# A change to a kernel

A Trainium2 kernel in raw Bass. Each change is traced through the code before it is run; then its result is given, and at the end why.

## The inputs

From the reference program:

~~~python
D_MODEL = 1024
BATCH = 1
SEQ = 2048
DEPTH = 1
CHUNK = 64
N_META = 16
HEAD_DIM = 64
N_Q_HEADS = 16
N_KV_HEADS = 2
Q_PER_KV = N_Q_HEADS // N_KV_HEADS
ATTN_WIDTH = N_Q_HEADS * HEAD_DIM
KV_WIDTH = N_KV_HEADS * HEAD_DIM
WINDOW = 128
WINDOW_CHUNKS = WINDOW // CHUNK
ROT_DIM = HEAD_DIM // 4
ROPE_THETA = 500000.0
POOL_WINDOWS = (2, 4, 8, 16)
N_POOL_GROUPS = len(POOL_WINDOWS)
POOL_WIDTH = D_MODEL
POOL_GROUP_DIM = POOL_WIDTH // N_POOL_GROUPS
MIX_WIDTH = ATTN_WIDTH + POOL_WIDTH
SPLIT_SIZES = (ATTN_WIDTH, KV_WIDTH, KV_WIDTH, ATTN_WIDTH, POOL_WIDTH, POOL_WIDTH)
IN_WIDTH = sum(SPLIT_SIZES)
SPLIT_POINTS = tuple(int(s) for s in np.cumsum(SPLIT_SIZES)[:-1])
EPS = 1e-6
NEG_INF = -1e30
kernel_name = "hymba_swa_sink_pool_hybrid"
_drawn_inputs = setup_inputs
def setup_inputs(seed: int = 0) -> dict:
    key = jax.random.key(seed)
    ks = jax.random.split(key, 9)
    f32 = jnp.float32
    x = jax.random.normal(ks[0], (BATCH, SEQ, D_MODEL), f32)
    meta_tokens = jax.random.normal(ks[1], (N_META, D_MODEL), f32)
    norm_gain = 1.0 + 0.02 * jax.random.normal(ks[2], (DEPTH, D_MODEL), f32)
    w_in = jax.random.normal(ks[3], (DEPTH, D_MODEL, IN_WIDTH), f32) * (D_MODEL ** -0.5)
    attn_sinks = jax.random.normal(ks[4], (DEPTH, N_Q_HEADS), f32)
    w_pool = jax.random.normal(ks[5], (DEPTH, N_POOL_GROUPS, POOL_GROUP_DIM, POOL_GROUP_DIM), f32) * (POOL_GROUP_DIM ** -0.5)
    pool_scale = 1.0 + 0.1 * jax.random.normal(ks[6], (DEPTH, POOL_WIDTH), f32)
    w_out = jax.random.normal(ks[7], (DEPTH, MIX_WIDTH, D_MODEL), f32) * (MIX_WIDTH ** -0.5)
    final_norm_gain = 1.0 + 0.02 * jax.random.normal(ks[8], (D_MODEL,), f32)
    return {"x": x, "meta_tokens": meta_tokens, "norm_gain": norm_gain, "w_in": w_in,
            "attn_sinks": attn_sinks, "w_pool": w_pool, "pool_scale": pool_scale,
            "w_out": w_out, "final_norm_gain": final_norm_gain}
def setup_inputs(seed=0):
    import zlib
    import numpy as np
    out = dict(_drawn_inputs(seed))
    spreads = {}
    factors = {'meta_tokens': 2.77, 'norm_gain': 5.472, 'attn_sinks': 8.0, 'final_norm_gain': 2.996}
    for name, (base, spread) in spreads.items():
        noise = np.random.default_rng([zlib.crc32(name.encode()), seed]).standard_normal(out[name].shape)
        drawn = base * np.exp(spread * noise) if base else spread * noise
        out[name] = jnp.asarray(drawn.astype(out[name].dtype))
    for name, factor in factors.items():
        out[name] = (out[name] * factor).astype(out[name].dtype)
    return out
~~~

## The kernel

This version passes the check below. Parts that the changes do not touch are left out, as marked.

~~~python
from contextlib import ExitStack
import numpy as np
import concourse.bass as bass
from concourse import mybir
F32 = mybir.dt.float32
F32R = mybir.dt.float32r
ACT = mybir.ActivationFunctionType
ALU = mybir.AluOpType
AXX = mybir.AxisListType.X
P = 128
D = 1024
KT = D // P
SEQ = 2048
META = 16
CH = 64
HD = 64
HALVES = 2
TOK = SEQ // HALVES
NTT = TOK // P
NCH = TOK // CH
TB = 512
NTB = TOK // TB
HT = 8
PT = 8
NG = 4
KEYS = META + 2 * CH
# ... lines 27 to 32 stand in the diff
GROUP_BLOCKS = 6
B_BLOCKS = NG * GROUP_BLOCKS
C_STEPS = HT + PT
TG = 2
TPG = NTT // TG
C_BLOCKS = TG * C_STEPS
BLOCKS = A_TILES + B_BLOCKS + C_BLOCKS
USES = A_TILES + B_BLOCKS
FREES = HT + 4 * NG
def build(nc, x, meta, wa, wb, wp, wo, gain_n, gain_f, consts, ident_d, rot, rot_meta, out):
    ctx = ExitStack()
    with ctx:
# ... lines 45 to 49 left out
        def place(name, shape, dt=F32):
            size = 4 * int(np.prod(shape[1:]))
            offset = cursor[0]
            cursor[0] += (size + 31) // 32 * 32
            return at(offset, name, shape, dt), offset
        zh, zh_at = place("zh", [P, NTT, KT, P], F32R)
        zl, zl_at = place("zl", [P, NTT, KT, P], F32R)
        rows_in = [at(offset + 4 * TPG * D, name, [P, TPG, D]) for name, offset in (("rows0", zh_at), ("rows1", zl_at))]
        gates, g_at = place("gates", [P, HT, TOK])
        rows = [rows_in[0], at(g_at, "rows1_out", [P, TPG, D])]
        meta_rows = at(g_at, "meta_rows", [META, D])
# ... lines 61 to 68 stand in the diff
        sin_t = at(pool_at + 4096, "sin_t", [P, TOK])
        gainn = at(pool_at + 8192, "gainn", [P, D])
        swapped = at(pool_at + 12288, "swapped", [P, TOK])
        junk = at(pool_at + 12288, "junk", [P, D])
        r_at = cursor[0]
        pth, pth_at = place("pth", [P, 2, TB], F32R)
        ptl, _ = place("ptl", [P, 2, TB], F32R)
        probs = at(pth_at, "probs", [P, 4, 2 * KEYS])
        ptm, _ = place("ptm", [P, TB], F32R)
        qh, _ = place("qh", [P, HT * CH], F32R)
        ql, _ = place("ql", [P, HT * CH], F32R)
        kmask, _ = place("kmask", [P, 2, CH])
        km, _ = place("km", [P, META])
        kms, _ = place("kms", [P, META])
# ... lines 83 to 88 stand in the diff
        ubuf, u_at = place("ubuf", [P, PRE + TOK])
        rotsrc = at(u_at, "rotsrc", [P, TOK])
        gsh = at(u_at, "gsh", [P, 2, TB], F32R)
        wsum, wsum_at = place("wsum", [P, META + TOK])
        gsl = at(wsum_at, "gsl", [P, 2, TB], F32R)
        vtok, vtok_at = place("vtok", [P, NTT, P])
        gainf = at(vtok_at, "gainf", [P, D])
        kh, _ = place("kh", [P, 2, KPITCH], F32R)
        kl, _ = place("kl", [P, 2, KPITCH], F32R)
        vh, _ = place("vh", [P, 4, HD], F32R)
        vl, _ = place("vl", [P, 4, HD], F32R)
        vmeta, _ = place("vmeta", [P, P], F32R)
        ident, _ = place("ident", [P, P])
        halo, _ = place("halo", [P, PT, META])
        zm, _ = place("zm", [P, KT, 2, META], F32R)
        cst, _ = place("cst", [P, 32])
        rotm, _ = place("rotm", [P, 2, META])
# ... lines 106 to 113 stand in the diff
        ssq, std, rstd = small[:, 0:4], small[:, 4:8], small[:, 8:12]
        epst = small[:, 12:13]
        nsinks = stat[:, 64:72]
        ps = ctx.enter_context(nc.psum_tensor("ps", [P, 8, TB], F32))
        OB, SPARE, PB = 4, 5, (6, 7)
        def sem(name):
            return ctx.enter_context(nc.semaphore(name))
        ident_in = sem("ident_in")
        const_in = sem("const_in")
        meta_in = sem("meta_in")
        gn_first, gn_in = sem("gn_first"), sem("gn_in")
        gf_in = sem("gf_in")
        rot_tab = sem("rot_tab")
        x_first = [sem(f"x_first{i}") for i in range(4)]
        x_in = [sem(f"x_in{i}") for i in range(4)]
        res_in = sem("res_in")
        w_in = [sem(f"w_in{i}") for i in range(2)]
        out_last = sem("out_last")
        out_done = [sem(f"out_done{i}") for i in range(TG)]
        zm_step = sem("zm_step")
        z_ssq, z_std, z_rstd, z_norm, z_t, z_hi, z_lo = (sem("z_" + n) for n in ("ssq", "std", "rstd", "norm", "t", "hi", "lo"))
        w_hi, w_lo, c_used = sem("w_hi"), sem("w_lo"), sem("c_used")
        pb_done = [sem(f"pb_done{i}") for i in range(2)]
        pb_free = [sem(f"pb_free{i}") for i in range(2)]
# ... lines 138 to 144 stand in the diff
        d_sum, d_rcp, p_ready, t_done = sem("d_sum"), sem("d_rcp"), sem("p_ready"), sem("t_done")
        pt_hi, pt_lo = sem("pt_hi"), sem("pt_lo")
        o_done, o_gate = sem("o_done"), sem("o_gate")
        qs_hi, qs_lo, ks_m, ks_hi, qs_ready = sem("qs_hi"), sem("qs_lo"), sem("ks_m"), sem("ks_hi"), sem("qs_ready")
        vw_hi, vw_lo = sem("vw_hi"), sem("vw_lo")
        u_in, u_sum, u_pool, u_hi, u_lo, u_halo = (sem("u_" + n) for n in ("in", "sum", "pool", "hi", "lo", "halo"))
        gs_hi, gs_lo, gs_first = sem("gs_hi"), sem("gs_lo"), sem("gs_first")
        c_done, h_add = sem("c_done"), sem("h_add")
        f_ssq, f_std, f_rstd, f_out = sem("f_ssq"), sem("f_std"), sem("f_rstd"), sem("f_out")
        zero_r = sem("zero_r")
        eps_r = sem("eps_r")
        psc_r = sem("psc_r")
        def block_a(h, a):
            return BLOCKS * h + a
        def block_b(h, g, r):
            return BLOCKS * h + A_TILES + GROUP_BLOCKS * g + r
# ... lines 161 to 189 left out
        def size_b(r):
            return SMALL if r >= 4 else 1024
        block = ctx.enter_context(nc.Block())
        @block.sync
        def _(sp):
# ... lines 195 to 205 left out
            for h in range(HALVES):
# ... lines 207 to 212 left out
                with sp.Fori(0, NG) as g:
                    for r in range(4):
                        load(block_b(h, g, r), r % 2, wb[g, r])
                    for r in range(2):
                        load(block_b(h, g, 4 + r), r, wp[g, r], SMALL)
                for tg in range(TG):
                    with sp.Fori(0, C_STEPS // 2) as i:
                        for slot in range(2):
                            load(block_c(h, tg, 2 * i + slot), slot, wo[2 * i + slot])
            for t in range(TPG):
                sp.wait_ge(f_out, NTT * (HALVES - 1) + TPG + t + 1)
                sp.dma_start(out[HALVES - 1, TPG + t], rows[1][:, t, :]).then_inc(out_last, 16)
            sp.wait_ge(out_last, 16 * TPG)
# ... lines 226 to 236 stand in the diff
            def load_tables(h):
                gp.dma_start(cos_t[:, :], rot[h, 0]).then_inc(rot_tab, 16)
                gp.dma_start(sin_t[:, :], rot[h, 1]).then_inc(rot_tab, 16)
            def store_rows(h, tg):
                with pool.Fori(0, TPG) as t:
                    pool.wait_ge(f_out, NTT * h + TPG * tg + t + 1)
                    gp.dma_start(out[h, TPG * tg + t], rows[tg][:, t, :]).then_inc(out_done[tg], 16)
            for h in range(HALVES):
                for t in range(4, NTT):
                    pool.wait_ge(z_t, NTT * h + t - 4 + 1)
                    gp.dma_start(xr[:, t - 4, :], x[h, t]).then_inc(x_in[t - 4], 16)
                if h == 0:
                    load_tables(0)
                else:
                    store_rows(h - 1, TG - 1)
                pool.wait_ge(rot_tab, 32 * (h + 1))
                if h == 0:
                    pool.wait_ge(const_in, 32)
                def times_cos(r):
                    settle(pool)
                    pool.wait_ge(rot_sw, r + 1)
                    gp.tensor_tensor(rotsrc[:, :], rotsrc[:, :], cos_t[:, :], ALU.mult).then_inc(rot_cos, 1)
                times_cos((1 + HT) * h)
                if h == 0:
                    pool.wait_ge(km_sw, 1)
                    gp.tensor_tensor(km[:, :], km[:, :], rotm[:, 0, :], ALU.mult).then_inc(km_chain, 1)
                    gp.tensor_tensor(kms[:, :], kms[:, :], rotm[:, 1, :], ALU.mult).then_inc(km_chain, 1)
                    pool.wait_ge(km_chain, 2)
                    gp.tensor_tensor(km[:, :], km[:, :], kms[:, :], ALU.add).then_inc(km_chain, 1)
                    pool.wait_ge(km_chain, 3)
                    pool.wait_ge(zero_r, 1)
                    pool.wait_ge(s_done, 1)
                    for kv in range(2):
                        gp.tensor_tensor(kmm[:, kv, :], km[:, :], cst[:, kv:kv + 1].to_broadcast([P, META]), ALU.mult).then_inc(km_chain, 1)
                    pool.wait_ge(km_chain, 5)
                    gp.tensor_copy(kh[:, 0, META0:KPITCH].rearrange("p (k t) -> p k t", t=META), kmm[:, :, :]).then_inc(km_chain, 1)
                    pool.wait_ge(km_chain, 6)
                    gp.tensor_tensor(kl[:, 0, META0:KPITCH].rearrange("p (k t) -> p k t", t=META), kmm[:, :, :],
                                     kh[:, 0, META0:KPITCH].bitcast(F32).rearrange("p (k t) -> p k t", t=META), ALU.subtract).then_inc(km_done, 1)
                    pool.wait_ge(m_ev, 2)
                    for kv in range(2):
                        last = gp.tensor_tensor(vmm[:, META * kv:META * kv + META], vm[:, :], cst[:, kv:kv + 1].to_broadcast([P, META]), ALU.mult)
                    last.then_inc(vmm_r, 1)
                with pool.Fori(0, HT) as j:
                    times_cos((1 + HT) * h + 1 + j)
                pool.wait_ge(rot_done, (1 + HT) * (h + 1))
                gp.memset(ubuf[:, 0:PRE - META], 0.0).then_inc(u_halo, 1)
                with pool.Fori(0, NCH // 2) as pair:
                    for slot in range(2):
                        n = NCH * h + 2 * pair + slot
# ... lines 287 to 290 left out
                        gp.tensor_tensor(kmask[:, :, :], qk[:, c, 0:1, :].to_broadcast([P, 2, CH]),
                                         cst[:, 0:2].unsqueeze(2).to_broadcast([P, 2, CH]), ALU.mult).then_inc(ks_m, 1)
                        gp.tensor_copy(qh[:, :].rearrange("p (j t) -> p j t", t=CH), qk[:, c, 1:1 + HT, :]).then_inc(qs_hi, 1)
                        settle(pool)
                        pool.wait_ge(ks_m, n + 1)
                        gp.tensor_copy(kh[:, :, keys], kmask[:, :, :]).then_inc(ks_hi, 1)
                        settle(pool)
                        pool.wait_ge(qs_hi, n + 1)
                        gp.tensor_tensor(ql[:, :].rearrange("p (j t) -> p j t", t=CH), qk[:, c, 1:1 + HT, :],
                                         qh[:, :].bitcast(F32).rearrange("p (j t) -> p j t", t=CH), ALU.subtract).then_inc(qs_lo, 1)
# ... lines 301 to 326 left out
        def _(act):
            sc = nc.scalar
            def split_hi(h, pos, slot, size=1024):
# ... lines 330 to 336 left out
                sc.activation(wh[:, slot, 0:size], wraw[:, slot, 0:size], ACT.Copy).then_inc(w_hi, 1)
            def square(src, junk, acc):
                return sc.activation(junk, src, ACT.Square, scale=1.0 / 32.0, accum_out=acc)
            def z_head(h, t):
                if h == 0 and t < 4:
                    act.wait_ge(x_first[t], 16)
                else:
                    act.wait_ge(x_in[t % 4], 16 * (2 * h + t // 4))
                square(xr[:, t % 4, :], junk[:, :], ssq[:, t % 4:t % 4 + 1]).then_inc(z_ssq, 1)
                act.wait_ge(z_ssq, NTT * h + t + 1)
                sc.activation(std[:, t % 4:t % 4 + 1], ssq[:, t % 4:t % 4 + 1], ACT.Sqrt, bias=epst).then_inc(z_std, 1)
            def z_tail(h, t):
                act.wait_ge(z_t, NTT * h + t + 1)
                sc.activation(zh[:, t, :, :].rearrange("p k t -> p (k t)"),
                              ps[:, z_bank(t):z_bank(t) + 2, :].rearrange("p b n -> p (b n)"), ACT.Copy).then_inc(z_hi, 1)
            def final_stats(h, t, spill=junk[:, :]):
                k = NTT * h + t
                act.wait_ge(h_add, k + 1)
# ... lines 355 to 360 stand in the diff
                    sc.activation(f_sd[:, 3:4], epst, ACT.Sqrt)
                    z_head(0, 0)
# ... lines 363 to 379 stand in the diff
                def to_rotary(h, a, r):
                    for tb in range(NTB):
                        act.wait_ge(pb_done[tb], use_a(h, a) + 1)
                        if tb == 0:
                            act.wait_ge(rot_done, r)
                        i = sc.activation(rotsrc[:, tb * TB:tb * TB + TB], ps[:, PB[tb], :], ACT.Copy)
                        i.then_inc(rot_in, 1)
                def copy_v(h, tb):
                    act.wait_ge(pb_done[1], use_a(h, 0) + tb + 1)
                    sc.activation(wsum[:, tb * TB:tb * TB + TB], ps[:, PB[1], :], ACT.Copy).then_inc(v_in, 1)
                def copy_k(h, tb):
                    act.wait_ge(pb_done[0], use_a(h, 0) + tb + 1)
                    sc.activation(rotsrc[:, tb * TB:tb * TB + TB], ps[:, PB[0], :], ACT.Copy).then_inc(rot_in, 1)
                z_head(h, 4)
                z_head(h, 5)
                split_hi(h, 1, 1)
# ... lines 396 to 401 stand in the diff
                    z_tail(h, t)
# ... lines 403 to 413 stand in the diff
                        final_stats(h - 1, t, ps[:, 2:4, :].rearrange("p b n -> p (b n)"))
                    act.wait_ge(f_out, NTT * h)
                act.wait_ge(v_t, h + 1)
                sc.activation(vtok[:, :, :].rearrange("p m f -> p (m f)"), ps[:, 0:2, :].rearrange("p b n -> p (b n)"), ACT.Copy).then_inc(v_tok, 1)
                if h == 0:
                    act.wait_ge(vm_t, 1)
                    sc.activation(vmeta[0:32, :], ps[0:32, SPARE, 0:P], ACT.Copy)
                    sc.activation(vmeta[32:64, :], ps[0:32, SPARE, 0:P], ACT.Copy).then_inc(vm_hi, 1)
                def tanh(use, tb):
                    act.wait_ge(pb_done[tb], use + 1)
                    sc.activation(wsum[:, tb * TB:tb * TB + TB], ps[:, PB[tb], :], ACT.Tanh, scale=0.5).then_inc(tanh_r, 1)
# ... lines 425 to 430 left out
                with act.Fori(0, NG) as g:
                    for sub in range(4):
# ... lines 433 to 441 left out
                        sc.activation(esink, sarg, ACT.Exp).then_inc(s_exp, 1)
                        if sub in (1, 2):
                            ut = PT * h + 2 * g + sub - 1
                            act.wait_ge(u_pool, ut + 1)
                            sc.activation(plh[:, sub - 1, :], wsum[:, META:META + TOK], ACT.Copy).then_inc(u_hi, 1)
                        def copy_out(tb):
                            if sub < 2:
                                act.wait_ge(pb_done[tb], use_b(h, g, sub) + 1)
                                if tb == 0:
                                    act.wait_ge(u_halo, (1 + PT) * h + 1 + 2 * g + sub + h)
                                sc.activation(ubuf[:, PRE + tb * TB:PRE + tb * TB + TB], ps[:, PB[tb], :], ACT.Copy).then_inc(u_in, 1)
                            else:
                                if sub == 2 and tb == 0:
# ... lines 455 to 460 stand in the diff
                        sc.activation(vh[lo_p:hi_p, 0:4:3, :], vtok[lo_p:hi_p, 2 * g + sub // 2, :].rearrange("p (k d) -> p k d", k=2),
                                      ACT.Copy).then_inc(vw_hi, 1)
                        act.wait_ge(t_done, n + 1)
                        for kv in range(2):
                            sc.activation(pth[:, kv, :], ps[:, kv, :], ACT.Copy).then_inc(pt_hi, 1)
                        sc.activation(ptm[0:32, :], ps[0:32, 2, :], ACT.Copy).then_inc(pt_hi, 1)
                        sc.activation(ptm[64:96, :], ps[0:32, 2, :], ACT.Copy).then_inc(pt_hi, 1)
# ... lines 468 to 470 left out
                def gated_hi(tg, e, slot):
                    slot_free_c(act, h, tg, e)
                    sc.activation(gsh[:, slot, :], gates[:, e, tg * TB:tg * TB + TB], ACT.Copy).then_inc(gs_hi, 1)
                act.wait_ge(o_gate, NCH * h + NCH // TG + CREDIT)
                sc.activation(gsh[:, 0, :], gates[:, 0, 0:TB], ACT.Copy).then_inc(gs_hi, 1)
# ... lines 476 to 478 left out
                for tg in range(TG):
                    last_group = h + 1 == HALVES and tg + 1 == TG
# ... lines 481 to 502 left out
        def _(dve):
            ve = nc.vector
            def split_lo(b, slot, size=1024):
                dve.wait_ge(w_hi, b + 1)
                ve.tensor_tensor(wl[:, slot, 0:size], wraw[:, slot, 0:size], wh[:, slot, 0:size].bitcast(F32), ALU.subtract).then_inc(w_lo, 1)
# ... lines 508 to 512 left out
            def z_head(h, t):
                i = t % 4
                dve.wait_ge(z_std, NTT * h + t + 1)
                ve.reciprocal(rstd[:, i:i + 1], std[:, i:i + 1]).then_inc(z_rstd, 1)
                dve.wait_ge(z_rstd, NTT * h + t + 1)
                ve.scalar_tensor_tensor(xr[:, i, :], xr[:, i, :], rstd[:, i:i + 1], gainn[:, :], ALU.mult, ALU.mult).then_inc(z_norm, 1)
            def z_tail(h, t):
                dve.wait_ge(z_hi, NTT * h + t + 1)
                ve.tensor_tensor(zl[:, t, :, :].rearrange("p k t -> p (k t)"),
                                 ps[:, z_bank(t):z_bank(t) + 2, :].rearrange("p b n -> p (b n)"),
                                 zh[:, t, :, :].rearrange("p k t -> p (k t)").bitcast(F32), ALU.subtract).then_inc(z_lo, 1)
            def final_rows(h, t):
                k = NTT * h + t
                i = t % 4
                dve.wait_ge(f_std, k + 1)
                ve.reciprocal(f_rs[:, i:i + 1], f_sd[:, i:i + 1]).then_inc(f_rstd, 1)
                dve.wait_ge(f_rstd, k + 1)
                row = rows[t // TPG][:, t % TPG, :]
                ve.scalar_tensor_tensor(row, row, f_rs[:, i:i + 1], gainf[:, :], ALU.mult, ALU.mult).then_inc(f_out, 1)
            dve.wait_ge(gn_first, 16)
            z_head(0, 0)
# ... lines 534 to 541 stand in the diff
            dve.wait_ge(zm_step, 2)
            ve.reciprocal(f_rs[0:META, 0:1], f_sd[0:META, 0:1]).then_inc(zm_step, 1)
            dve.wait_ge(zm_step, 3)
            ve.scalar_tensor_tensor(meta_rows[:, :], meta_rows[:, :], f_rs[0:META, 0:1], gainn[0:META, :], ALU.mult, ALU.mult).then_inc(zm_step, 1)
            dve.wait_ge(const_in, 32)
# ... lines 547 to 554 stand in the diff
                        z_tail(h, t)
                SWAP = [(i + 8) % 16 if i < 16 else i for i in range(32)]
                def swap(r):
                    dve.wait_ge(rot_in, 2 * r + 2)
                    hold()
# ... lines 560 to 562 left out
                def rotate(r, dst):
                    dve.wait_ge(rot_sin, r + 1)
                    dve.wait_ge(rot_cos, r + 1)
                    hold()
                    ve.tensor_tensor(dst, rotsrc[:, :].rearrange("p (c t) -> p c t", t=CH),
# ... lines 568 to 574 stand in the diff
                z_head(h, 4)
                z_head(h, 5)
# ... lines 577 to 596 stand in the diff
                else:
                    dve.wait_ge(out_done[1], 16 * TPG * h)
                with dve.Fori(0, HT) as j:
                    split_lo(block_a(h, 3 + 2 * j), 1)
                    swap((1 + HT) * h + 1 + j)
                    split_lo(block_a(h, 4 + 2 * j), 0)
                    rotate((1 + HT) * h + 1 + j, qk[:, :, 1 + j, :])
                    for tb in range(NTB):
                        silu(gates[:, j, tb * TB:tb * TB + TB], use_a(h, 3 + 2 * j), (2 * HT + 2 * PT) * h + 2 * j + tb + 1, tb)
                with dve.Fori(0, NG) as g:
                    for sub in range(4):
# ... lines 608 to 616 left out
                        ve.tensor_reduce(mx, scores, AXX, ALU.max).then_inc(s_max, 1)
# ... lines 618 to 620 left out
                        ve.tensor_tensor(sarg, negm, sinks, ALU.add).then_inc(s_sarg, 1)
                        if sub in (1, 2):
                            ut = PT * h + 2 * g + sub - 1
                            dve.wait_ge(u_in, 2 * ut + 2)
                            if h == 0:
                                dve.wait_ge(m_ev, 2 + ut + 1)
                            hold()
                            ve.tensor_tensor_scan(wsum[:, :], ubuf[:, META:PRE + TOK], ubuf[:, bass.ds(META - (2 << g), META + TOK)], 0.0,
                                                  ALU.add, ALU.subtract).then_inc(u_sum, 1)
                            dve.wait_ge(u_sum, ut + 1)
                            ve.scalar_tensor_tensor(wsum[:, META:META + TOK], wsum[:, META:META + TOK], cst[:, bass.ds(2 + g, 1)],
                                                    ubuf[:, PRE:PRE + TOK], ALU.mult, ALU.subtract).then_inc(u_pool, 1)
                            if h == 0:
                                ve.tensor_copy(halo[:, 2 * g + sub - 1, :], ubuf[:, TOK + PRE - META:TOK + PRE]).then_inc(u_halo, 1)
# ... lines 635 to 641 stand in the diff
                        ve.reciprocal(rden, dsum).then_inc(d_rcp, 1)
# ... lines 643 to 648 stand in the diff
                        def gate_tile(tb):
                            if sub >= 2:
# ... lines 651 to 663 stand in the diff
                        dve.wait_ge(pt_hi, 4 * n + 4)
                        ve.tensor_tensor(ptm[32:64, :], ps[0:32, 2, :], ptm[0:32, :].bitcast(F32), ALU.subtract).then_inc(pt_lo, 1)
                        gate_tile(1)
                        dve.wait_ge(o_done, n + 1 + CREDIT)
                        gslice = gates[:, 0:HT, bass.ds((4 * g + sub) * CH, CH)]
                        ve.scalar_tensor_tensor(gslice, ps[:, OB, :].rearrange("p (j t) -> p j t", t=CH), 0.5, gslice, ALU.mult, ALU.mult).then_inc(o_gate, 1)
                    split_lo(block_b(h, g, 5), 1, SMALL)
                    for dt in range(2):
                        if dt == 1:
                            split_lo(block_b(h, g, 6), 0)
                        for tb in range(NTB):
                            dve.wait_ge(pb_done[tb], use_b(h, g, 4 + dt) + 1)
                            gt = gates[:, HT + 2 * g + dt, tb * TB:tb * TB + TB]
                            ve.scalar_tensor_tensor(gt, ps[:, PB[tb], :], stat[:, bass.ds(56 + 2 * g + dt, 1)], gt, ALU.mult, ALU.mult).then_inc(pb_free[tb], 1)
                def gated_lo(tg, e, slot):
                    b = C_BLOCKS * h + C_STEPS * tg + e
                    dve.wait_ge(gs_hi, b + 1)
                    ve.tensor_tensor(gsl[:, slot, :], gates[:, e, tg * TB:tg * TB + TB], gsh[:, slot, :].bitcast(F32), ALU.subtract).then_inc(gs_lo, 1)
# ... lines 682 to 684 left out
                for tg in range(TG):
                    last_group = h + 1 == HALVES and tg + 1 == TG
# ... lines 687 to 700 left out
                    with dve.Fori(peeled // 2, C_STEPS // 2 - 1) as i:
# ... lines 702 to 704 left out
                    if not last_group:
                        split_lo(block_c(h, tg, C_STEPS - 1) + 1, 0)
                    if tg + 1 < TG:
                        gated_lo(tg + 1, 0, 0)
# ... lines 709 to 717 stand in the diff
            def rhs_z(z, tb, k):
                return z[:, tb * (TB // P):(tb + 1) * (TB // P), k, :]
            def project_hi_first(slot, z_lo_count):
                for k in range(KT):
                    w_h, w_l = wh[:, slot, k * P:k * P + P], wl[:, slot, k * P:k * P + P]
                    te.matmul(ps[:, PB[0], :], w_h, rhs_z(zh, 0, k), start=k == 0, stop=False)
                    te.matmul(ps[:, PB[0], :], w_l, rhs_z(zh, 0, k), start=False, stop=False)
                pe.wait_ge(z_lo, z_lo_count)
                for k in range(KT):
                    last = te.matmul(ps[:, PB[0], :], wh[:, slot, k * P:k * P + P], rhs_z(zl, 0, k), start=False, stop=k == KT - 1)
                last.then_inc(pb_done[0], 1)
            def project(slot, tb, k0, k1, bank=None):
                bank = tb if bank is None else bank
                for k in range(k0, k1):
                    w_h, w_l = wh[:, slot, k * P:k * P + P], wl[:, slot, k * P:k * P + P]
                    te.matmul(ps[:, PB[bank], :], w_h, rhs_z(zh, tb, k), start=k == 0, stop=False)
                    te.matmul(ps[:, PB[bank], :], w_h, rhs_z(zl, tb, k), start=False, stop=False)
                    last = te.matmul(ps[:, PB[bank], :], w_l, rhs_z(zh, tb, k), start=False, stop=k == KT - 1)
                if k1 == KT:
                    last.then_inc(pb_done[bank], 1)
# ... lines 738 to 748 stand in the diff
                    pe.wait_ge(z_lo, NTT * h + t - 2)
                elif h > 0:
                    pe.wait_ge(h_add, NTT * h - TPG + t + 1)
# ... lines 752 to 767 stand in the diff
                    for tb in range(NTB):
                        bank_free(tb)
                        project(slot, tb, 0, KT)
# ... lines 771 to 776 stand in the diff
                if h == 0:
                    pe.wait_ge(zm_step, 7)
                project(1, 0, 0, 4, bank=1)
                z_transpose(h, 7)
                project(1, 0, 4, KT, bank=1)
                pe.wait_ge(z_lo, NTT * (h + 1))
                pe.wait_ge(rot_in, 2 * (1 + HT) * h + 1)
                project(0, 1, 0, KT, bank=0)
# ... lines 785 to 797 stand in the diff
                last.then_inc(v_t, 1)
                if h == 0:
                    pe.wait_ge(vmm_r, 1)
                    te.transpose(ps[0:32, SPARE, 0:P], vmm[:, :], ident[:, :]).then_inc(vm_t, 1)
                project(0, 1, 0, KT)
                def gate_tile(j):
                    tile_a(3 + 2 * j, 1, lambda tb: pe.wait_ge(rot_in, 2 * ((1 + HT) * h + 1 + j) + tb + 1))
# ... lines 805 to 811 left out
                with pe.Fori(0, NG) as g:
                    for sub in range(4):
# ... lines 814 to 816 left out
                        for u in range(4):
# ... lines 818 to 822 left out
                            last = te.matmul(so, q_l, k_h, start=False, stop=True)
# ... lines 824 to 826 left out
                        def bank_free(tb):
                            if sub in (1, 2):
                                pe.wait_ge(u_in, 2 * (ut - 1) + tb + 1)
                            else:
                                pe.wait_ge(pb_free[tb], FREES * h + HT + 4 * g + sub // 3 + CREDIT)
                        bank_free(0)
                        project(slot, 0, 0, KT)
                        if h == 0 and sub < 2:
                            pe.wait_ge(m_ev, 2 + 2 * g + sub)
                            project_meta(slot)
                        bank_free(1)
                        project(slot, 1, 0, 3)
                        pe.wait_ge(p_ready, n + 1)
                        for kv in range(2):
                            for u in range(4):
                                te.transpose(ps[:, kv, u * P:u * P + P], probs[:, u, kv * KPITCH:kv * KPITCH + 2 * CH], ident[:, :])
# ... lines 843 to 848 stand in the diff
                        pe.wait_ge(o_gate, n + CREDIT)
                        ob = ps[:, OB, :]
                        for kv in range(2):
                            v_h = vh[:, 2 * kv:2 * kv + 2, :].rearrange("p a d -> p (a d)")
                            v_l = vl[:, 2 * kv:2 * kv + 2, :].rearrange("p a d -> p (a d)")
                            te.matmul(ob, v_h, pth[:, kv, :], start=kv == 0, stop=False)
                            te.matmul(ob, v_h, ptl[:, kv, :], start=False, stop=False)
                            te.matmul(ob, v_l, pth[:, kv, :], start=False, stop=False)
                        te.matmul(ob, vmeta[0:96, :], ptm[0:96, :], start=False, stop=True).then_inc(o_done, 1)
                    for dt in range(2):
                        pe.wait_ge(w_lo, block_b(h, g, 4 + dt) + 1)
                        pe.wait_ge(u_lo, PT * h + 2 * g + 2)
                        for tb in range(NTB):
                            pe.wait_ge(pb_free[tb], FREES * h + HT + 4 * g + 2 + dt + CREDIT)
                            mo = ps[:, PB[tb], :]
                            for ct in range(2):
# ... lines 865 to 867 left out
                                last = te.matmul(mo, m_l, plh[:, ct, tb * TB:tb * TB + TB], start=False, stop=ct == 1)
                            last.then_inc(pb_done[tb], 1)
                for tg in range(TG):
                    def step(e, slot, first=False, final=False):
# ... lines 872 to 876 left out
                        for t in range(TPG):
# ... lines 878 to 885 left out
                            for dh in range(2):
                                w_h, w_l = wh[:, slot, dh * TB:dh * TB + TB], wl[:, slot, dh * TB:dh * TB + TB]
# ... lines 888 to 890 left out
                                last = te.matmul(co, g_l, w_h, start=False, stop=final)
# ... lines 892 to 968 left out
~~~

## The check

Each version is built for the chip and then run in the instruction-level simulator with its race detector on. The run must end, and the outputs must be finite and agree with the reference within bounds. A version can fail by a data race, a semaphore race, a deadlock, NaN or inf, wrong values, a read of memory that it has not written, or a refusal by the build. The simulator fills memory that was never written with NaN and refuses most reads of bytes that still belong to an earlier tile.

## Change 1, to the kernel above

~~~diff
--- before.py
+++ after.py
@@ -27,6 +27,7 @@
 KPITCH = KEYS + META
 META0 = 2 * CH
 EPS = 1e-6
+WARM = 20
 SCALE = HD ** -0.5
 PRE = 32
 A_TILES = 2 + 2 * HT
@@ -61,8 +62,7 @@
         qk, qk_at = place("qk", [P, NCH, 1 + HT, CH])
         gates = at(g_at, "gates_all", [P, HT + PT, TOK])
         wraw, _ = place("wraw", [P, 2, 1024])
-        wh, _ = place("wh", [P, 2, 1024], F32R)
-        wl, _ = place("wl", [P, 2, 1024], F32R)
+        wsplit, _ = place("wsplit", [P, 2, 2, 1024], F32R)
         plh, pool_at = place("plh", [P, 2, TOK], F32R)
         pll, _ = place("pll", [P, 2, TOK], F32R)
         cos_t = at(pool_at, "cos_t", [P, TOK])
@@ -83,6 +83,7 @@
         kmm, _ = place("kmm", [P, 2, META])
         vm, _ = place("vm", [P, META])
         vmm, _ = place("vmm", [P, 2 * META])
+        mprod, _ = place("mprod", [P, 2 * P])
         assert cursor[0] <= r_at + 4 * 4096
         xr = at(r_at, "xr", [P, 4, D])
         cursor[0] = r_at + 4 * 4096
@@ -106,8 +107,8 @@
         stat, _ = place("stat", [P, 72])
         small, _ = place("small", [P, 16])
         assert cursor[0] <= 229344, cursor[0]
-        kvmask, invw, negfirst = cst[:, 0:2], cst[:, 2:6], cst[:, 6:10]
         sinks, pscale = cst[:, 10:18], cst[:, 18:26]
+        wh, wl = wsplit[:, :, 0, :], wsplit[:, :, 1, :]
         mx, negm, sarg, esink = (stat[:, 8 * i:8 * i + 8] for i in range(4))
         den, dsum, rden, pgate = (stat[:, 8 * i:8 * i + 8] for i in range(4, 8))
         f_ss, f_sd, f_rs = (stat[:, 8 * i:8 * i + 4] for i in range(3))
@@ -138,7 +139,7 @@
         rot_in, rot_sw, rot_sin, rot_cos, rot_done = (sem("rot_" + n) for n in ("in", "sw", "sin", "cos", "done"))
         v_in, v_t, v_tok = sem("v_in"), sem("v_t"), sem("v_tok")
         vmm_r, vm_t, vm_hi, vm_done = sem("vmm_r"), sem("vm_t"), sem("vm_hi"), sem("vm_done")
-        m_done, m_ev = sem("m_done"), sem("m_ev")
+        m_prod, m_sb, m_done, m_ev = sem("m_prod"), sem("m_sb"), sem("m_done"), sem("m_ev")
         km_sw, km_chain, km_done = sem("km_sw"), sem("km_chain"), sem("km_done")
         tanh_r = sem("tanh_r")
         s_done, s_mask, s_max, s_negm, s_sarg, s_exp = (sem("s_" + n) for n in ("done", "mask", "max", "negm", "sarg", "exp"))
@@ -226,11 +227,11 @@
         @block.gpsimd
         def _(pool):
             gp = nc.gpsimd
+            gp.memset(kh[:, :, :].bitcast(F32), 0.0).then_inc(zero_r, 1)
             gp.dma_start(ident[:, :], ident_d).then_inc(ident_in, 16)
             gp.dma_start(cst[:, :], consts).then_inc(const_in, 16)
             gp.dma_start(rotm[:, :, :], rot_meta).then_inc(const_in, 16)
             gp.dma_start(meta_rows[:, :], meta).then_inc(meta_in, 16)
-            gp.memset(kh[:, :, :].bitcast(F32), 0.0).then_inc(zero_r, 1)
             gp.memset(kl[:, :, :].bitcast(F32), 0.0).then_inc(s_done, CREDIT)
             gp.memset(vh[:, :, :].bitcast(F32), 0.0).then_inc(o_gate, CREDIT)
             gp.memset(vl[:, :, :].bitcast(F32), 0.0).then_inc(o_done, CREDIT)
@@ -355,6 +356,9 @@
                 square(rows[t // TPG][:, t % TPG, :], spill, f_ss[:, t % 4:t % 4 + 1]).then_inc(f_ssq, 1)
                 act.wait_ge(f_ssq, k + 1)
                 sc.activation(f_sd[:, t % 4:t % 4 + 1], f_ss[:, t % 4:t % 4 + 1], ACT.Sqrt, bias=epst).then_inc(f_std, 1)
+            def copy_meta(count):
+                act.wait_ge(m_prod, count + 1)
+                sc.activation(mprod[0:2 * META, :], ps[0:2 * META, SPARE, 0:2 * P], ACT.Copy).then_inc(m_sb, 1)
             for h in range(HALVES):
                 if h == 0:
                     act.wait_ge(eps_r, 1)
@@ -363,17 +367,15 @@
                     z_head(0, 1)
                     z_tail(0, 0)
                     z_head(0, 2)
+                    z_head(0, 3)
                     z_tail(0, 1)
-                    z_head(0, 3)
+                    z_tail(0, 2)
                     split_hi(0, 0, 0)
-                    z_tail(0, 2)
                     z_tail(0, 3)
                     act.wait_ge(meta_in, 16)
                     square(meta_rows[:, :], junk[0:META, :], f_ss[0:META, 0:1]).then_inc(zm_step, 1)
                     act.wait_ge(zm_step, 1)
                     sc.activation(f_sd[0:META, 0:1], f_ss[0:META, 0:1], ACT.Sqrt, bias=epst[0:META]).then_inc(zm_step, 1)
-                    act.wait_ge(zm_step, 5)
-                    sc.activation(zm[:, :, 0, :], ps[:, PB[1], 0:KT * META].rearrange("p (k t) -> p k t", t=META), ACT.Copy).then_inc(zm_step, 1)
                 else:
                     for t in range(4):
                         z_tail(h, t)
@@ -396,6 +398,9 @@
                 z_head(h, 6)
                 z_head(h, 7)
                 copy_k(h, 0)
+                if h == 0:
+                    act.wait_ge(zm_step, 5)
+                    sc.activation(zm[:, :, 0, :], ps[:, PB[1], 0:KT * META].rearrange("p (k t) -> p k t", t=META), ACT.Copy).then_inc(zm_step, 1)
                 if h > 0:
                     act.wait_ge(out_done[0], 16 * TPG * h)
                 for t in range(4, NTT):
@@ -403,11 +408,11 @@
                 copy_v(h, 0)
                 copy_k(h, 1)
                 if h == 0:
-                    act.wait_ge(m_done, 1)
+                    copy_meta(0)
                 split_hi(h, 2, 0)
                 copy_v(h, 1)
                 if h == 0:
-                    act.wait_ge(m_done, 2)
+                    copy_meta(1)
                 else:
                     act.wait_ge(z_lo, NTT * (h + 1))
                     for t in range(TPG, NTT):
@@ -455,6 +460,8 @@
                                     act.wait_ge(u_lo, PT * h + 2 * g + 2)
                                 tanh(use_b(h, g, sub), tb)
                         copy_out(0)
+                        if h == 0 and sub < 2:
+                            copy_meta(2 + 2 * g + sub)
                         slot = sub % 2
                         lo_p, hi_p = slot * CH, slot * CH + CH
                         act.wait_ge(o_done, n + CREDIT)
@@ -534,8 +541,8 @@
             z_head(0, 1)
             z_tail(0, 0)
             z_head(0, 2)
+            z_head(0, 3)
             z_tail(0, 1)
-            z_head(0, 3)
             split_lo(0, 0)
             z_tail(0, 2)
             z_tail(0, 3)
@@ -547,8 +554,6 @@
             ve.tensor_scalar(pgate, pscale, 0.5, None, ALU.mult).then_inc(psc_r, 1)
             ve.tensor_scalar(nsinks, sinks, -1.0, None, ALU.mult).then_inc(psc_r, 1)
             dve.wait_ge(psc_r, 2)
-            dve.wait_ge(zm_step, 6)
-            ve.tensor_tensor(zm[:, :, 1, :], ps[:, PB[1], 0:KT * META].rearrange("p (k t) -> p k t", t=META), zm[:, :, 0, :].bitcast(F32), ALU.subtract).then_inc(zm_step, 1)
             for h in range(HALVES):
                 if h > 0:
                     for t in range(4):
@@ -568,7 +573,7 @@
                                      swapped[:, :].rearrange("p (c t) -> p c t", t=CH), ALU.add).then_inc(rot_done, 1)
                 def meta_sum(dst, count):
                     dve.wait_ge(m_done, count + 1)
-                    ve.tensor_reduce(dst, ps[:, SPARE, 0:2 * META].rearrange("p (l t) -> p t l", l=2), AXX, ALU.add).then_inc(m_ev, 1)
+                    ve.tensor_reduce(dst, ps[:, SPARE, 2 * P:2 * P + 2 * META].rearrange("p (l t) -> p t l", l=2), AXX, ALU.add).then_inc(m_ev, 1)
                 def silu(dst, use, count, tb):
                     dve.wait_ge(tanh_r, count)
                     ve.scalar_tensor_tensor(dst, wsum[:, tb * TB:tb * TB + TB], 1.0, ps[:, PB[tb], :], ALU.add, ALU.mult).then_inc(pb_free[tb], 1)
@@ -577,20 +582,23 @@
                 split_lo(block_a(h, 1), 1)
                 z_head(h, 6)
                 z_head(h, 7)
+                if h == 0:
+                    dve.wait_ge(zm_step, 6)
+                    ve.tensor_tensor(zm[:, :, 1, :], ps[:, PB[1], 0:KT * META].rearrange("p (k t) -> p k t", t=META), zm[:, :, 0, :].bitcast(F32), ALU.subtract).then_inc(zm_step, 1)
                 for t in range(4, NTT):
                     z_tail(h, t)
-                if h == 0:
-                    meta_sum(km[:, :], 0)
                 split_lo(block_a(h, 2), 0)
                 dve.wait_ge(rot_tab, 32 * (h + 1))
                 swap((1 + HT) * h)
                 if h == 0:
+                    meta_sum(km[:, :], 0)
                     ve.stream_shuffle(kms[:, :], km[:, :], SWAP).then_inc(km_sw, 1)
+                rotate((1 + HT) * h, qk[:, :, 0, :])
+                if h == 0:
                     meta_sum(vm[:, :], 1)
                 else:
                     for t in range(TPG, NTT):
                         final_rows(h - 1, t)
-                rotate((1 + HT) * h, qk[:, :, 0, :])
                 if h == 0:
                     dve.wait_ge(vm_hi, 1)
                     ve.tensor_tensor(vmeta[64:96, :], ps[0:32, SPARE, 0:P], vmeta[0:32, :].bitcast(F32), ALU.subtract).then_inc(vm_done, 1)
@@ -635,7 +643,6 @@
                         if h > 0 and sub < 2:
                             dve.wait_ge(u_halo, 1 + PT + 1 + 2 * g + sub)
                             ve.tensor_copy(ubuf[:, PRE - META:PRE], halo[:, 2 * g + sub, :]).then_inc(u_halo, 1)
-                        split_lo(block_b(h, g, sub + 1), (sub + 1) % 2, size_b(sub + 1))
                         dve.wait_ge(s_exp, n + 1)
                         ve.tensor_tensor(dsum, den, esink, ALU.add).then_inc(d_sum, 1)
                         dve.wait_ge(d_sum, n + 1)
@@ -643,6 +650,7 @@
                         dve.wait_ge(d_rcp, n + 1)
                         pr = probs[:, :, :].rearrange("p u (k s) -> p (u k) s", k=2)
                         ve.tensor_tensor(pr, pr, rden.unsqueeze(2).to_broadcast([P, 8, KEYS]), ALU.mult).then_inc(p_ready, 1)
+                        split_lo(block_b(h, g, sub + 1), (sub + 1) % 2, size_b(sub + 1))
                         if sub in (1, 2):
                             dve.wait_ge(u_hi, ut + 1)
                             ve.tensor_tensor(pll[:, sub - 1, :], wsum[:, META:META + TOK], plh[:, sub - 1, :].bitcast(F32), ALU.subtract).then_inc(u_lo, 1)
@@ -651,13 +659,13 @@
                                 silu(gates[:, HT + 2 * g + sub - 2, tb * TB:tb * TB + TB], None,
                                      (2 * HT + 2 * PT) * h + 2 * HT + 2 * (2 * g + sub - 2) + tb + 1, tb)
                         gate_tile(0)
-                        if h == 0 and sub < 2:
-                            meta_sum(ubuf[:, PRE - META:PRE], 2 + 2 * g + sub)
                         slot = sub % 2
                         lo_p, hi_p = slot * CH, slot * CH + CH
                         dve.wait_ge(vw_hi, n + 1)
                         ve.tensor_tensor(vl[lo_p:hi_p, 0:4:3, :], vtok[lo_p:hi_p, 2 * g + sub // 2, :].rearrange("p (k d) -> p k d", k=2),
                                          vh[lo_p:hi_p, 0:4:3, :].bitcast(F32), ALU.subtract).then_inc(vw_lo, 1)
+                        if h == 0 and sub < 2:
+                            meta_sum(ubuf[:, PRE - META:PRE], 2 + 2 * g + sub)
                         for kv in range(2):
                             dve.wait_ge(pt_hi, 4 * n + kv + 1)
                             ve.tensor_tensor(ptl[:, kv, :], ps[:, kv, :], pth[:, kv, :].bitcast(F32), ALU.subtract)
@@ -709,9 +717,8 @@
                     dve.wait_ge(res_in, 16 * (NTT * h + TPG * (tg + 1)))
                     for t in range(TPG):
                         add_rows(tg, t)
-                        if last_group and t > 0:
-                            final_rows(h, TPG + t - 1)
-            final_rows(HALVES - 1, NTT - 1)
+            for t in range(TPG, NTT):
+                final_rows(HALVES - 1, t)
         @block.tensor
         def _(pe):
             te = nc.tensor
@@ -738,11 +745,15 @@
                 return last
             def project_meta(slot):
                 for k in range(KT):
-                    w_h, w_l = wh[:, slot, k * P:k * P + P], wl[:, slot, k * P:k * P + P]
-                    te.matmul(ps[:, SPARE, 0:2 * META], w_h, zm[:, k, :, :].rearrange("p l t -> p (l t)"), start=k == 0, stop=False)
-                    last = te.matmul(ps[:, SPARE, 0:META], w_l, zm[:, k, 0, :], start=False, stop=k == KT - 1)
+                    last = te.matmul(ps[0:2 * META, SPARE, 0:2 * P], zm[:, k, :, :].rearrange("p l t -> p (l t)"),
+                                     wsplit[:, slot, :, k * P:k * P + P], start=k == 0, stop=k == KT - 1)
+                last.then_inc(m_prod, 1)
+            def turn_meta(count):
+                pe.wait_ge(m_sb, count + 1)
+                for l in range(2):
+                    last = te.matmul(ps[:, SPARE, 2 * P:2 * P + 2 * META], mprod[0:2 * META, l * P:l * P + P],
+                                     ident[0:2 * META, 0:2 * META], start=l == 0, stop=l == 1)
                 last.then_inc(m_done, 1)
-                return last
             def z_transpose(h, t):
                 pe.wait_ge(z_norm, NTT * h + t + 1)
                 if t >= 3:
@@ -752,16 +763,14 @@
                 for k in range(KT):
                     last = te.transpose(ps[:, z_bank(t) + k // 4, (k % 4) * P:(k % 4) * P + P], xr[:, t % 4, k * P:k * P + P], ident[:, :])
                 last.then_inc(z_t, 1)
+            pe.wait_ge(zero_r, 1)
+            with pe.Fori(0, WARM):
+                te.matmul(ps[:, SPARE, 0:2 * KEYS], kh[:, 0, 0:P], kh[:, :, :].rearrange("p k s -> p (k s)")[:, 0:2 * KEYS], start=True, stop=True)
             pe.wait_ge(ident_in, 16)
             for h in range(HALVES):
                 for t in range(4):
                     z_transpose(h, t)
-                if h == 0:
-                    pe.wait_ge(zm_step, 4)
-                    for k in range(KT):
-                        last = te.transpose(ps[:, PB[1], k * META:k * META + META], meta_rows[:, k * P:k * P + P], ident[0:META, 0:META])
-                    last.then_inc(zm_step, 1)
-                else:
+                if h > 0:
                     pe.wait_ge(h_add, NTT * h)
                 def tile_a(a, slot, bank_free):
                     pe.wait_ge(w_lo, block_a(h, a) + 1)
@@ -771,6 +780,11 @@
                 pe.wait_ge(w_lo, block_a(h, 0) + 1)
                 pe.wait_ge(z_hi, NTT * h + 4)
                 project_hi_first(0, NTT * h + 4)
+                if h == 0:
+                    pe.wait_ge(zm_step, 4)
+                    for k in range(KT):
+                        last = te.transpose(ps[:, PB[1], k * META:k * META + META], meta_rows[:, k * P:k * P + P], ident[0:META, 0:META])
+                    last.then_inc(zm_step, 1)
                 for t in range(4, 7):
                     z_transpose(h, t)
                 pe.wait_ge(w_lo, block_a(h, 1) + 1)
@@ -785,13 +799,19 @@
                 if h == 0:
                     project_meta(0)
                 pe.wait_ge(v_in, 2 * h + 1)
-                project(1, 1, 0, KT, bank=1)
+                project(1, 1, 0, 4, bank=1)
+                if h == 0:
+                    turn_meta(0)
+                project(1, 1, 4, KT, bank=1)
                 if h == 0:
                     pe.wait_ge(m_ev, 1)
                     project_meta(1)
                 pe.wait_ge(w_lo, block_a(h, 2) + 1)
                 pe.wait_ge(rot_in, 2 * (1 + HT) * h + 2)
-                project(0, 0, 0, KT)
+                project(0, 0, 0, 4)
+                if h == 0:
+                    turn_meta(1)
+                project(0, 0, 4, KT)
                 pe.wait_ge(v_in, 2 * (h + 1))
                 for m in range(NTT):
                     last = te.transpose(ps[:, m // 4, (m % 4) * P:(m % 4) * P + P], wsum[:, m * P:m * P + P], ident[:, :])
@@ -843,6 +863,8 @@
                         for u in range(4):
                             last = te.transpose(ps[0:32, 2, u * P:u * P + P], probs[:, u, META0:KPITCH], ident[:, :])
                         last.then_inc(t_done, 1)
+                        if h == 0 and sub < 2:
+                            turn_meta(2 + 2 * g + sub)
                         project(slot, 1, 3, KT)
                         pe.wait_ge(pt_lo, n + 1)
                         pe.wait_ge(vw_lo, n + 1)
~~~

### Trace

1. Hunks in order.
- `WARM = 20`: a trip count.
- `wh`, `wl` become views of `wsplit` [P,2,2,1024].
- `mprod` [P,256] F32 is added in the region that `xr` overlays.
- Unused `cst` names are dropped; semaphores `m_prod`, `m_sb` are added.
- gpsimd: the `kh` memset (`zero_r`) moves ahead of the DMAs.
- ACT: `copy_meta` is added; `z_head(0, 3)` and `z_tail(0, 2)` move earlier; the `zm` hi copy moves after `copy_k(h, 0)`; the `m_done` waits become `copy_meta`; phase B gains `copy_meta(2 + 2g + sub)`.
- DVE: `z_head(0, 3)` moves earlier; the `zm` lo subtract moves into the half loop; `meta_sum` reads SPARE columns 256:288; `meta_sum(km)` follows `swap`; `rotate((1 + HT) * h, ...)` moves ahead of the `meta_sum(vm)` / `final_rows` branch; the phase B `split_lo` and `meta_sum` move later; the last `final_rows` leave the add loop.
- PE: a new `project_meta`, `turn_meta`, a warm-up loop, later meta transposes, and split projections around `turn_meta`.

2. Space for `mprod`. From `r_at`: pth 4096, ptl 8192, ptm 10240, qh 12288, ql 14336, kmask 14848, km 14912, kms 14976, kmm 15104, vm 15168, vmm 15296, mprod 16320. The assert allows 16384, so it fits. `wsplit` has the bytes of the old pair.
`mprod` at 15296..16320 lies in `xr` slot 3. Can `copy_meta(0)` overwrite row tile 7? It waits `m_prod` 1, from `project_meta(0)`, which PE issues after `z_transpose(h, 7)`; the Trainium skill states that matmuls complete in program order. That closes it.

3. Warm-up. It reads `kh[:, 0, 0:P]` and the first 288 of 320 flattened elements. `pe.wait_ge(zero_r, 1)` follows the memset of all of `kh`, so every byte read is written. The output is 288 fp32 in SPARE, within one bank. Later SPARE writes come from PE in order. gpsimd writes `kh` again only after `km_sw`, which depends on later PE work. No hazard remains here.

4. Meta product. `project_meta` writes `ps[0:32, SPARE, 0:256]`: stationary `zm[:, k]` is [128,32], moving `wsplit[:, slot, :, k*P:k*P+P]` is [128,2,128]. Rows are (z hi, z lo) by token; columns are W hi, W lo. `turn_meta` forms `mprod[0:32, l*P:...].T @ ident[0:32,0:32]`, accumulated over l, giving [128,32]; `meta_sum` then adds the two z parts. The lo-lo product is added too, which is harmless. Both operands of the turn are F32.
Does its `start` damage anything? It clears the bits of bank 5, where the product group is finished and already copied (`m_sb`), and the data stay. The interrupted projections accumulate in banks 6 and 7, untouched by it.
Bank order: project, then ACT through `m_prod`, then turn through `m_sb`, then DVE through `m_done`, then the next project through `m_ev`. No two engines overlap in bank 5 along this chain.

5. `zm` move, h = 0. PE runs `project_hi_first` (bank 6, `pb_done[0]` = 1), waits `zm_step` 4, and transposes into bank 7, making 5. ACT has run z_heads 4 to 7 and `copy_k(0, 0)`, which needs only `pb_done[0]` 1; its copy makes 6. DVE, after z_heads 6 and 7, waits 6 and makes 7. PE meanwhile runs z_transposes 4 to 6, whose `z_lo` needs are 2, 3 and 4, all met by the first four tails. Then `zm_step` 7 precedes `project(1, 0, 0, 4, bank=1)` into bank 7. The order has no cycle.

6. Reordered starts at h = 0. DVE `z_head(0, 3)` before `z_tail(0, 1)` needs `z_std` 4, and ACT issues `z_head(0, 3)` before its own `z_tail(0, 1)`. DVE `split_lo(0, 0)` needs `w_hi` 1, which ACT gives after `z_tail(0, 2)`; that needs `z_t` 3, and `z_transpose(0, 2)` has no `z_lo` wait. These run.

7. Is slot 0 still protected from block 2? The old `m_done` 1 wait held `split_hi(h, 2, 0)` until `project_meta(0)` had read the weights. `copy_meta(0)` now waits `m_prod` 1, set by the last matmul of that product. Equivalent.

8. The `rotate` move at h = 0. DVE: `split_lo` for block 2, `swap(0)`, `meta_sum(km)` (`m_done` 1; PE's `turn_meta(0)` needs `m_sb` 1 and `v_in` 1, both from ACT), shuffle with `km_sw`, then `rotate(0)` waiting `rot_sin` 1 and `rot_cos` 1. gpsimd at h = 0 runs `load_tables(0)`, so nothing there depends on DVE work behind the rotate, and `times_cos(0)` precedes its `km_sw` wait. `rot_cos` reaches 1. Then `meta_sum(vm)` follows `m_done` 2; `m_ev` 2 releases `vmm`. The first half gets through this point.

9. The same move at h = 1, where the branch is `final_rows`. DVE now issues `rotate((1 + HT) * h, qk[:, :, 0, :])` with r = 9 first, whose `dve.wait_ge(rot_cos, r + 1)` needs 10. Only afterwards does it issue `for t in range(TPG, NTT): final_rows(h - 1, t)`.
Who raises `rot_cos` to 10? h = 0 gave nine increments: one for `times_cos(0)` and eight from the `Fori`. The tenth is `times_cos((1 + HT) * h)` on gpsimd at h = 1. What precedes it there? `store_rows(h - 1, TG - 1)`, that is `store_rows(0, 1)`, whose waits are `pool.wait_ge(f_out, NTT * h + TPG * tg + t + 1)` = 0 + 4 + t + 1, so 5, 6, 7, 8.

10. Can `f_out` reach 5 without DVE passing the rotate? Its producer is DVE `final_rows`, once per row tile. Tiles 4 to 7 of half 0 are the ones behind the rotate. The stats for them, `final_stats(h - 1, t, ...)`, are likewise issued by ACT in half 1 after `copy_v(h, 1)`. Earlier calls can cover tiles 0 to 3 only, for a total of 4; lines 687 to 700 are left out, but an earlier finish of tiles 4 to 7 would also need `f_std` from that ACT code. The old special case in the add loop was guarded by `last_group`, so it gave half 0 nothing.
The cycle: DVE holds at `rot_cos` 10; gpsimd holds at `f_out` 5 in the store loop, before `times_cos(9)`; `f_out` 5 sits behind the rotate on DVE. Each queue runs its waits in order, so neither moves. ACT also stops at `act.wait_ge(f_out, NTT * h)` = 8. The old order, `final_rows` then `rotate`, released gpsimd first.

11. Remaining places. `split_lo` after the probability multiply still waits `w_hi`, which does not depend on `p_ready` in the printed ACT order. The phase B `meta_sum` after `vw_lo` needs `turn_meta`, which follows `t_done`; PE waits `pt_lo` and `vw_lo` only after it, and ACT's `copy_meta` comes right after `copy_out(0)`. No second cycle shows. The final `final_rows` loop only delays the last stores.

12. Weighing. The meta product path, the bank order and the aliasing all close. The moved `rotate` makes DVE and gpsimd wait on each other in the second half on every schedule, and nothing earlier fails. The forecast is a hang at the start of half 1, with DVE at `rot_cos` 10 and gpsimd at `f_out` 5.

Verdict before the run: it deadlocks (chance of passing: 4 in 100).

### Result

The version failed with a data race.

~~~text
RaceCondition: Single-core race (core 0)
READ(km_74) without proper synchronization with prior op WRITE(km_74) which is DVE instruction #39, but this READ is only synchronized with DVE instructions through #37.
Prior Instruction I-1798 : DVE TensorReduce wait:S[m_done]>=1 out=[dt.float32@km_74_set:[[16, 128], [1, 16]]] in=[dt.float32@ps_set+2816:[[4096, 128], [1, 16], [16, 2]]] op=AluOpType.add axis=AxisListType.X  update:S[m_ev]++1
Current Instruction I-1799 : DVE StreamShuffle out=[dt.float32@kms_75_set:[[16, 128], [1, 16]]] in=[dt.float32@km_74_set:[[16, 128], [1, 16]]] mask=(8, 9, 10, 11, 12, 13, 14, 15, 0, 1, 2, 3, 4, 5, 6, 7, 16, 17, 18, 19, 20, 21, 22, 23, 24, 25, 26, 27, 28, 29, 30, 31)  update:S[km_sw]++1
~~~

## Trying a fix

The message says that I-1799, the DVE `stream_shuffle`, reads `km` while synchronized with DVE only through #37; the write of `km`, I-1798, is DVE #39. Change 1 moved `meta_sum(km[:, :], 0)` from before `split_lo` and `swap` to the line directly in front of the shuffle. Queue order does not make the sum's result visible, and I-1799 carries no wait. The sum raises `m_ev` to 1, so a DVE wait for that count supplies the order and keeps the move. The other sums have such waits: `m_ev` 2 for `vm`, `2 + ut + 1` before the scan. Steps 9 and 10 also found a cycle behind this fault: with gpsimd's `store_rows` ahead of `times_cos`, half 1 needs `final_rows` before `rotate`. Giving only half 0 the new order breaks it.

~~~diff
--- before.py
+++ after.py
@@ -593,11 +593,12 @@
                 if h == 0:
                     meta_sum(km[:, :], 0)
+                    dve.wait_ge(m_ev, 1)
                     ve.stream_shuffle(kms[:, :], km[:, :], SWAP).then_inc(km_sw, 1)
-                rotate((1 + HT) * h, qk[:, :, 0, :])
-                if h == 0:
+                    rotate((1 + HT) * h, qk[:, :, 0, :])
                     meta_sum(vm[:, :], 1)
                 else:
                     for t in range(TPG, NTT):
                         final_rows(h - 1, t)
+                    rotate((1 + HT) * h, qk[:, :, 0, :])
                 if h == 0:
                     dve.wait_ge(vm_hi, 1)
~~~

`m_ev` reaches 1 only when the `km` sum completes, and that sum stands before the wait, so the shuffle is ordered without a cycle. In half 1 `final_rows` again brings `f_out` to 8 before DVE waits for `rot_cos` 10, which frees gpsimd's stores. No count or space changes. The remaining risk is a later fault in the phase B meta path or the final rows, which the early stop hid; their printed waits close, so a pass is likelier. Chance of passing: 80 in 100.

The patched version passed the check.

The run confirms that the patched version as a whole passes the check; it was not run on a chip. The `m_ev` wait cures the race by adding only the order that the shuffle needs. The restored half 1 order takes back part of the change: there `rotate` again follows `final_rows`, while half 0 keeps the move. No run tested those lines alone, so the hang of steps 9 and 10 remains a trace result.

## Why change 1 failed

The deciding rule is in the Trainium skill's VectorE page: the pipeline DRAIN does not make a same-engine read-after-write safe.

In the passing kernel `split_lo(block_a(h, 2), 0)` and `swap((1 + HT) * h)` stood between the sum and the shuffle. None of their printed waits is on `m_ev`. Lines 560 to 562 of `swap` and the body of `hold()` are left out, so what protected the read there is not shown: likely a wait inside `swap` or `hold()`.

A chip would likely be harmed: the page measured stale reads for adjacent DVE operations without a semaphore, though this pair was not run on one.

The trace in hindsight. Step 8 went wrong. It lists "`meta_sum(km)` (...), shuffle with `km_sw`" and follows only the waits across engines; that the shuffle sees the finished reduce was assumed. Its "The first half gets through this point" is therefore false. The code showed two adjacent DVE instructions without a wait, while `z_head` waits `z_rstd` between its own two dependent DVE operations. Step 12's "nothing earlier fails" rests on that gap and is false.

The printed counts of steps 9 and 10 hold, but lines 687 to 700, on which the hang also rests, are left out. The forecast likely named a later fault and missed the first.

To carry over. When a change moves a VectorE or ScalarE producer next to its consumer on the same engine, check for a wait between them that orders the producer's completion, on its own semaphore or on one that is raised only after it; waits that used to lie in between may have been the only protection.
